# A change to a kernel

A Trainium2 kernel in Tile. Each change is traced through the code before it is run; then its result is given, and at the end why.

## The inputs

From the reference program:

~~~python
D_MODEL = 1024
BATCH = 1
SEQ = 256
DEPTH = 1
CHUNK = 64
GMLP_BLOCK = 128
GMLP_GROUPS = 4
GMLP_WIDTH = D_MODEL
GMLP_GROUP_DIM = GMLP_WIDTH // GMLP_GROUPS
SB_HEADS = 16
SB_HEAD_DIM = 64
SB_WIDTH = SB_HEADS * SB_HEAD_DIM
SB_QBLOCK = 128
D_FF = 2816
N_BRANCHES = 2
D_IN = 2 * GMLP_WIDTH + 3 * SB_WIDTH + N_BRANCHES * D_MODEL
EPS = 1e-6
DEPTH_2 = 2
N_HEADS = 16
HEAD_DIM = D_MODEL // N_HEADS
D_FF_2 = 4 * D_MODEL
N_A_LAYERS = DEPTH_2 // 2
N_B_LAYERS = DEPTH_2 - N_A_LAYERS
MOBA_BLOCK = 256
MOBA_TOPK = 3
MOBA_Q_CHUNK = 16
FOX_Q_BLOCK = 128
RMS_EPS = 1e-6
NEG_INF = -1e30
_drawn_inputs = setup_inputs
def setup_inputs(seed=0):
    out = dict(first_inputs(seed))
    for name, value in second_inputs(seed + 1).items():
        if name != "x":
            out[name + "_2"] = value
    return out
def setup_inputs(seed=0):
    import zlib
    import numpy as np
    out = dict(_drawn_inputs(seed))
    spreads = {}
    factors = {'b_gate': 5.164,
     'gmlp_ln_g': 4.17,
     'gmlp_ln_b': 3.738,
     'ff2_norm': 2.975,
     'attn_norm_2': 8.0,
     'kv_norm_2': 8.0,
     'mlp_norm_2': 3.553,
     'final_norm_2': 2.854}
    for name, (base, spread) in spreads.items():
        noise = np.random.default_rng([zlib.crc32(name.encode()), seed]).standard_normal(out[name].shape)
        drawn = base * np.exp(spread * noise) if base else spread * noise
        out[name] = __import__('jax').numpy.asarray(drawn.astype(out[name].dtype))
    for name, factor in factors.items():
        out[name] = (out[name] * factor).astype(out[name].dtype)
    return out
~~~

## The kernel

This version passes the check below. Parts that the changes do not touch are left out, as marked.

~~~python
from contextlib import ExitStack
import concourse.bass as bass
import concourse.tile as tile
from concourse import mybir
from concourse._compat import with_exitstack
F32 = mybir.dt.float32
F32R = mybir.dt.float32r
BF = mybir.dt.bfloat16
I32 = mybir.dt.int32
AF = mybir.ActivationFunctionType
OP = mybir.AluOpType
AX = mybir.AxisListType
D = 1024
T = 256
DFF = 2816
DFF2 = 4096
EPS = 1e-6
NEG = -1e30
RAW = 6
HI = 5
LO = 4
class Group:
    def __init__(self, ring, srcs, ktiles, xin, tok=False, stagger=0, wide=False):
        self.ring, self.srcs, self.ktiles, self.xin = ring, srcs, ktiles, xin
        self.tok, self.stagger, self.wide = tok, stagger, wide
        self.width = sum(c for _, _, c in srcs)
        self.banks = self.width // (128 if wide else 256)
        self.kph = 1024 // self.width
        self.ps = None
# ... lines 30 to 38 left out
):
    nc = tc.nc
    V, S, PE = nc.vector, nc.scalar, nc.tensor
    consts = ctx.enter_context(tc.tile_pool(name="consts", bufs=1))
    raws = ctx.enter_context(tc.tile_pool(name="raws", bufs=RAW))
    whis = ctx.enter_context(tc.tile_pool(name="whis", bufs=HI))
    wlos = ctx.enter_context(tc.tile_pool(name="wlos", bufs=LO))
    big = ctx.enter_context(tc.tile_pool(name="big", bufs=1))
    tmps = ctx.enter_context(tc.tile_pool(name="tmps", bufs=9))
    smalls = ctx.enter_context(tc.tile_pool(name="smalls", bufs=4))
    psum = ctx.enter_context(tc.tile_pool(name="psum", bufs=4, space=bass.MemoryType.PSUM))
    dram = ctx.enter_context(tc.tile_pool(name="dram", bufs=1, space=bass.MemoryType.DRAM))
    ctx.enter_context(tc.manual_schedule())
    def slot(i, shape, dt=F32, name="slot"):
        return big.tile(shape, dt, name=f"{name}{i}", tag=f"s{i}")
    def temp(dt=F32, name="tmp"):
        return tmps.tile([128, 768], dt, name=name, tag="tmp")
    def bank(ring):
        return psum.tile([128, 512], F32, name=f"ps{ring}", tag=f"ps{ring}")
    def flip(ring):
        return {"A": "B", "B": "A"}[ring]
    def both(ap):
        return ap.rearrange("p a t -> p (a t)")
    def raw32(ap):
        return ap.bitcast(F32)
    def v2(ap):
        return ap.rearrange("p (a b) -> p a b", a=2)
    def bc2(ap):
        return ap[:, None, :].to_broadcast([128, 2, T])
    halves, units, events, before, between = [], [], {}, {}, {}
    def at(u, fn, *a):
        events.setdefault(int(u), []).append((fn, a))
    def pre(u, fn, *a):
        before.setdefault(int(u), []).append((fn, a))
    def mid(u, fn, *a):
        between.setdefault(int(u), []).append((fn, a))
    def add(g):
        g.u0 = len(units)
        hs = []
        for k0 in range(0, g.ktiles, g.kph):
            hs.append(len(halves))
            halves.append((g, k0))
        n = len(hs) - g.stagger
        units.extend((g, [h]) for h in hs[:n])
        if g.stagger:
            units.append((g, hs[n:]))
        g.u1 = len(units) - 1
        return g
    raw_t, hi_t, lo_t = {}, {}, {}
    state = {"hi": 0, "lo": 0, "dma": 0}
    def issue_dma():
# ... lines 90 to 94 left out
        t = raws.tile([128, g.kph, g.width], F32, name="raw", tag="raw")
        raw_t[h] = t
        off = 0
        for i, (ap, c0, cols) in enumerate(g.srcs):
# ... lines 99 to 104 left out
    def split_hi(n):
        while state["hi"] <= min(n, len(halves) - 1):
            h = state["hi"]
            state["hi"] += 1
            hi_t[h] = whis.tile([128, 1024], F32R, name="whi", tag="whi")
            S.activation(hi_t[h], raw_t[h].rearrange("p k c -> p (k c)"), AF.Copy)
    def split_lo(n):
        while state["lo"] <= min(n, len(halves) - 1):
            h = state["lo"]
            state["lo"] += 1
            lo_t[h] = wlos.tile([128, 1024], F32R, name="wlo", tag="wlo")
            V.tensor_sub(lo_t[h], raw_t.pop(h).rearrange("p k c -> p (k c)"), raw32(hi_t[h]))
            issue_dma()
    def unit_mm(u):
# ... lines 119 to 123 left out
        def mm(b, dst, lhsT, rhs, stop):
            PE.matmul(dst, lhsT, rhs, start=not g.started[b], stop=stop, skip_group_check=True)
            g.started[b] = True
        def orders(i):
            return (("hi", "lo") if i % 2 == 0 or u < 4 else ("lo", "hi")) if g.wide else ((0, 1, 2),)
        def ws(h, kl, b, parts=(0, 1, 2), end=True):
            k = halves[h][1] + kl
            last = end and k == g.ktiles - 1
            if g.wide:
# ... lines 133 to 139 left out
                for i in parts if len(parts) == 1 else ():
                    mm(b, g.ps[b][:, T:] if i == 1 else g.ps[b][:, :T], wl if i == 2 else wh,
                       x[:, int(i == 1), :], False)
                return
            for j in range(2):
# ... lines 145 to 151 left out
        def tsm(h, kl, tok, chs, c=slice(0, 512), d=0):
# ... lines 153 to 156 left out
            for w in (hi_t[h], lo_t[h]):
                for ch in chs:
                    col = kl * g.width + ch * 512
                    b = tok * nch + ch + d
                    mm(b, g.ps[b][:, :c.stop - c.start], xh, w[:, col + c.start:col + c.stop], False)
            for ch in chs:
                col = kl * g.width + ch * 512
                b = tok * nch + ch + d
                mm(b, g.ps[b][:, :c.stop - c.start], xl, hi_t[h][:, col + c.start:col + c.stop], last)
        if g.tok:
            nch = g.width // 512
            if len(hs) > 1:
                for b in range(g.banks):
                    n = 1 if b < g.banks - 1 else 2
                    for i in range(n):
                        if i:
                            g.ps.append(bank(flip(g.ring)))
                            g.started.append(False)
                        for h, kl in seq:
                            tsm(h, kl, b // nch, (b % nch,), slice(i * 512 // n, (i + 1) * 512 // n), i)
# ... lines 177 to 180 left out
        elif len(hs) > 1:
            for b in range(g.banks):
                o = orders(u - g.u0 + b)
                for i in o:
                    for h, kl in seq:
# ... lines 186 to 193 left out
        else:
            o = orders(u - g.u0)
            for i in o:
                if u == 1 and i == o[-1]:
# ... lines 198 to 201 left out
    gains0 = tmps.tile([128, 768], F32, name="gains0", tag="tmp")
    V.memset(gains0[:, :128], 0.0)
    jp = consts.tile([128, 128], I32)
    nc.gpsimd.iota(jp, pattern=[[1, 128]], base=0, channel_multiplier=-1)
    ident = consts.tile([128, 128], F32)
    V.tensor_scalar(ident, jp, 0.0, None, op0=OP.is_equal)
    x_in = slot(0, [128, 2, D], name="xin")
    gains = consts.tile([128, 128], F32)
    V.memset(gains, 0.0)
    def rows(ap, r, n, dst=gains, eng=nc.sync):
        eng.dma_start(dst[r:r + n, :128], bass.AP(tensor=ap.tensor, offset=ap.offset, ap=[[128, n], [1, 128]]))
    def load_x(eng, b):
        eng.dma_start(
            x_in[:, :, b * 256:(b + 1) * 256],
            bass.AP(tensor=x.tensor, offset=x.offset + b * 256, ap=[[D, 128], [128 * D, 2], [1, 256]]))
# ... lines 217 to 219 left out
    bs_bc = consts.tile([128, 4, 128], F32)
    w_s = consts.tile([128, 4, 128], F32)
    wf_raw = consts.tile([128, 8, 16], F32)
    bf_col = consts.tile([16, 1], F32)
    def load_consts():
        rows(mix_norm, G_MIX, 8)
        rows(ff2_norm, G_FF2, 8)
        rows(final_norm, G_FIN, 8)
        rows(attn_norm_2, G_AT, 16)
        rows(kv_norm_2, G_KV, 8)
        rows(mlp_norm_2, G_MLP, 16)
        rows(b_gate, G_BG, 16)
        for dst, ap, pat in (
                (w_s, gmlp_w_s, [[128, 128], [128 * 128, 4], [1, 128]]),
                (bs_bc, gmlp_b_s, [[0, 128], [128, 4], [1, 128]]),
                (wf_raw, w_f_2, [[16, 128], [128 * 16, 8], [1, 16]]),
                (bf_col, b_f_2, [[1, 16], [1, 1]])):
            nc.sync.dma_start(dst, bass.AP(tensor=ap.tensor, offset=ap.offset, ap=pat))
    gcol = consts.tile([128, 128], F32)
    gfa = consts.tile([128, 8], F32)
    ones = consts.tile([128, 128], F32)
    V.memset(ones, 1.0)
    eps = consts.tile([128, 1], F32)
    V.memset(eps, EPS)
    one = ones[:, 0:1]
    eps2 = consts.tile([128, 1], F32)
    V.memset(eps2, EPS * EPS)
    xT = consts.tile([128, 8, T], F32)
    identb = consts.tile([128, 128], BF)
    maskS = consts.tile([128, 2, 128], BF)
    maskF = consts.tile([128, 256], BF)
    tri = consts.tile([128, 128], F32R)
    nones = consts.tile([128, 128], F32R)
    dist = consts.tile([128, 384], F32)
    maskA = consts.tile([128, 384], F32)
    wmT = consts.tile([128, 4, 128], F32)
    def late_consts(i):
        if i == 0:
            V.tensor_copy(identb, ident)
            for j in range(2):
                V.tensor_scalar(maskS[:, j, :], jp, 0.0, NEG, op0=OP.is_le, op1=OP.mult)
                V.tensor_scalar(maskF[:, j * 128:(j + 1) * 128], jp, 0.0, NEG, op0=OP.is_gt, op1=OP.mult)
        elif i == 1:
            V.tensor_scalar(tri, jp, 0.0, -1.0, op0=OP.is_le, op1=OP.mult)
            V.tensor_scalar(nones, ones, -1.0, None, op0=OP.mult)
            V.tensor_scalar(dist[:, 256:384], jp, -1.0, None, op0=OP.mult)
            V.tensor_copy(dist[:, 128:256], dist[:, 256:384])
        else:
            V.tensor_scalar(dist[:, 0:128], dist[:, 256:384], 128.0, None, op0=OP.add)
            V.memset(maskA[:, 0:128], 0.0)
            V.tensor_scalar(maskA[:, 128:256], jp, 0.0, NEG, op0=OP.is_gt, op1=OP.mult)
            V.tensor_scalar(maskA[:, 256:384], jp, 0.0, NEG, op0=OP.is_gt, op1=OP.mult)
    def w_s_prep(ring):
        p = bank(ring)
        for g in range(4):
            PE.transpose(p[:, g * 128:(g + 1) * 128], w_s[:, g, :], ident)
        V.tensor_copy(wmT, p.rearrange("p (g t) -> p g t", g=4))
        V.memset(wmT[64:128, :, 0:64], 0.0)
    def hn_tile():
        return [big.tile([128, 8, 2, T], F32R, name="hn", tag="hn")]
    def part(ts, k, i, n=1):
        per = 8 // len(ts) if len(ts) == 1 else 4
        v = ts[k // per][:, k % per:k % per + n, i, :]
        return v if n > 1 else v[:, 0, :]
    def xpair(ts, k):
        per = 8 // len(ts) if len(ts) == 1 else 4
        return ts[k // per][:, k % per]
    def split(hi, lo, src):
        S.activation(hi, src, AF.Copy)
        V.tensor_sub(lo, src, raw32(hi))
    def second(g, p, name="gs"):
        t = v2(temp(name=name)[:, :512])
        for j in range(2):
            S.activation(t[:, j, :], g.ps[2 * p + j][:, T:], AF.Copy)
        return t
    def first(g, p, t):
        for j in range(2):
            V.tensor_add(t[:, j, :], g.ps[2 * p + j][:, :T], t[:, j, :])
    def splits(n0, outs, i):
        for k in (n0, n0 + 1):
            for ts, cols in outs:
                if i == 0:
                    S.activation(part(ts, k, 0), xT[:, k, :], AF.Copy, scale=cols[:, k:k + 1])
                else:
                    V.scalar_tensor_tensor(part(ts, k, 1), xT[:, k, :], cols[:, k:k + 1], raw32(part(ts, k, 0)),
                                           op0=OP.mult, op1=OP.subtract)
    def resid(g, b, alpha, outs):
        xb = xT[:, 2 * b:2 * b + 2, :]
        V.scalar_tensor_tensor(xb, v2(g.ps[b]), alpha, xb, op0=OP.mult, op1=OP.add)
        splits(2 * b, outs, 0)
        splits(2 * b, outs, 1)
    def resid_wide(u, g, p, n0, alpha, outs):
        t = second(g, p, "rs")
        xb = xT[:, n0:n0 + 2, :]
        def add_on():
            V.scalar_tensor_tensor(xb, t, alpha, xb, op0=OP.mult, op1=OP.add)
            for j in range(2):
                V.scalar_tensor_tensor(xb[:, j, :], g.ps[2 * p + j][:, :T], alpha, xb[:, j, :],
                                       op0=OP.mult, op1=OP.add)
        pre(u + 1, add_on)
        mid(u + 1, splits, n0, outs, 0)
        pre(u + 2, splits, n0, outs, 1)
    R = {}
    def squares(half, cols=None):
        sq = []
        for b in (2 * half, 2 * half + 1):
            t = temp(name="sq")
            if cols is None:
                S.activation(v2(t[:, :512]), xT[:, 2 * b:2 * b + 2, :], AF.Square)
            else:
                for j in range(2):
                    k = 2 * b + j
                    S.activation(t[:, j * T:(j + 1) * T], xT[:, k, :], AF.Square, scale=cols[:, k:k + 1])
            sq.append(t[:, :512])
        return sq
    def norm_at(u, ring, two=False, cols=False, fring=None):
        n = 512 if two else T
        gains_of = (None, gcol[:, G_FIN:G_FIN + 8]) if two else (None,)
        def a0():
            R.clear()
            R["acc"] = smalls.tile([128, 2, T], F32, name="acc", tag="acc", bufs=1)
            R["half"] = [squares(0, c) for c in gains_of]
        def a1():
            R["sq"] = [squares(1, c) for c in gains_of]
            for sq in R["half"]:
                V.tensor_add(sq[0], sq[0], sq[1])
        def b(i):
            h, sq = R["half"][i][0], R["sq"][i]
            V.tensor_add(sq[0], sq[0], sq[1])
            V.tensor_add(h, h, sq[0])
            V.tensor_add(R["acc"][:, i, :], h[:, :T], h[:, T:])
        def c():
            p = bank(ring)
            R["p"] = p
            PE.matmul(p[:, :n], ones, both(R["acc"])[:, :n], start=True, stop=True)
            r = smalls.tile([128, T], F32, name="rstd", tag="rstd", bufs=2)
            S.activation(r, p[:, :T], AF.Sqrt, bias=eps, scale=1.0 / D)
            R["r"] = r
        def d():
            r = R["r"]
            V.reciprocal(r, r)
            if not two:
                e(r)
        def d2():
            r = smalls.tile([128, T], F32, name="rstd2", tag="rstd", bufs=2)
            S.activation(r, R["p"][:, :T], AF.Copy, scale=EPS)
            V.tensor_add(r, r, R["p"][:, T:2 * T])
            S.activation(r, r, AF.Sqrt, bias=eps2, scale=1.0 / D)
            V.reciprocal(r, r)
            e(r)
        def d3(ks):
            for k in ks:
                V.scalar_tensor_tensor(xT[:, k, :], xT[:, k, :], gcol[:, G_FIN + k:G_FIN + k + 1], R["r"],
                                       op0=OP.mult, op1=OP.mult)
        def e(r):
            R["bc"] = r
            if cols:
                rq = smalls.tile([128, T], F32, name="rq", tag="rq", bufs=1)
                V.tensor_scalar(rq, r, 0.125, None, op0=OP.mult)
                R["q"] = rq
        def f():
            r = R["bc"]
            p = bank(fring or ring)
            for t in range(2):
                PE.transpose(p[:, t * 128:(t + 1) * 128], r[:, t * 128:(t + 1) * 128], ident)
            rc = smalls.tile([128, 2], F32, name="rcol", tag="rcol", bufs=2)
            V.tensor_copy(rc, p[:, :T].rearrange("p (t c) -> p t c", t=2)[:, :, 0])
            R["col"] = rc
        late = u == 0
        u += 2 * late
        pre(u + 1, a0)
        pre(u + 2, a1)
        mid(u + 2, b, 0)
        if two:
            mid(u + 3, b, 1)
        v = u + 4 if two else u + 3
        at(v, c)
        if two:
            pre(v + 1, d2)
            pre(v + 4, d)
            for i in range(4):
                pre(v + 5 + i, d3, (2 * i, 2 * i + 1))
        else:
            pre(v + 1, d)
        if cols:
            at(v + 3, f)
    def colsof(base, i=0):
        return gcol[:, base + 8 * i:base + 8 * i + 8]
    A, B = "A", "B"
    cur = {}
    def hn_in(k, nt):
        return xpair(cur["hn"], k)
    def fixed_in(name):
        def f(k, nt):
            ts = cur[name]
            assert (id(ts), k) in ready, (name, k)
            return xpair(ts, k)
        return f
    ready = set()
    def hidden(name, slots):
        def mk():
            cur[name] = [slot(i, [128, 4, 2, T], F32R, name=name) for i in slots]
        return mk
    def put_hidden(u, name, nt, src):
        ts = cur[name]
        def lo():
            V.tensor_sub(part(ts, nt, 1, 2), src, raw32(part(ts, nt, 0, 2)))
            ready.update((id(ts), nt + j) for j in range(2))
        S.activation(part(ts, nt, 0, 2), src, AF.Copy)
        pre(u + 1, lo)
    def ffn(ring, name, wg, wu, wd, slots):
        r, lead = ring, None
        for i in range(DFF // 256):
            g = add(Group(r, [(wg, 256 * i, 256), (wu, 256 * i, 256)], 8, hn_in, wide=True))
            if lead is None:
                lead = g
                at(g.u0, hidden(name, slots))
                norm_at(g.u0, flip(r) if g.u0 else r)
            def gate2(g=g):
                g.gate = second(g, 0, "gt")
            def early(g=g):
                first(g, 0, g.gate)
                first(g, 1, g.up)
            def gate1(g=g):
                if g.u0:
                    first(g, 0, g.gate)
                V.tensor_mul(g.gate, g.gate, bc2(R["bc"]))
            def gate0(g=g):
                S.activation(g.gate, g.gate, AF.Silu)
                if g.u0:
                    g.up = second(g, 1, "ut")
            def up2(g=g):
                g.up = second(g, 1, "ut")
            def up1(g=g):
                if g.u0:
                    first(g, 1, g.up)
                V.tensor_mul(g.up, g.up, bc2(R["bc"]))
                V.tensor_mul(g.up, g.up, g.gate)
            def up0(g=g, i=i):
                put_hidden(g.ev + 2, name, 2 * i, g.up)
            g.ev = max(g.u1, lead.u0 + 4 + (lead.u0 == 0))
            if g.u0 == 0:
                at(4, gate2)
                at(4, up2)
                pre(5, early)
            else:
                at(g.ev, gate2)
            pre(g.ev + 1, gate1)
            mid(g.ev + 1, gate0)
            pre(g.ev + 2, up1)
            mid(g.ev + 2, up0)
            r = flip(r)
        return down(r, wd, DFF // 128, fixed_in(name))
    def down(r, w, ktiles, xin, stagger=2):
        return [add(Group((r, flip(r))[i], [(w, 512 * i, 512)], ktiles, xin, stagger=i * stagger, wide=True))
                for i in range(2)]
    at(10, w_s_prep, B)
    for i in range(3):
        at(13 + 2 * i, late_consts, i)
    g1, u1, d1 = ff1_w_gate[0], ff1_w_up[0], ff1_w_down[0]
    ff1 = ffn(A, "ffa", g1, u1, d1, (1, 2, 3, 4, 5, 6))
    def resid_to(gs, alpha, bases, second=(8, 2)):
        outs = []
        def mk():
            cur["hn"] = hn_tile()
            outs.append((cur["hn"], bases[0]()))
        def mk2():
            if len(bases) > 1:
                cur["hn2"] = [slot(i, [128, 4, 2, T], F32R, name="kv") for i in second]
                outs.append((cur["hn2"], bases[1]()))
        at(gs[0].u1, mk)
        at(gs[0].u1, mk2)
        for i in range(4):
            if len(gs) > 1:
                g, p = gs[i // 2], i % 2
                u = g.u1 + p * (1 if g.stagger else 2)
                at(u, lambda u=u, g=g, p=p, i=i: resid_wide(u, g, p, 2 * i, alpha, outs))
            else:
                at(gs[0].u1 + i // 2, lambda i=i: resid(gs[0], i, alpha, outs))
    resid_to(ff1, 0.5, [lambda: colsof(G_MIX)])
    win = w_in[0]
    r = flip(ff1[1].ring)
    gates = []
    for i in range(4):
        gates.append(add(Group(r, [(win, 5120 + i * 512, 512)], 8, hn_in, wide=True)))
        r = flip(r)
    norm_at(gates[0].u0, flip(gates[0].ring), cols=True, fring=gates[0].ring)
    lnp = {}
    def ln_load():
        lnp["t"] = slot(2, [128, 2, D], name="lnp")
        for i, ap in enumerate((gmlp_ln_g, gmlp_ln_b)):
            S.dma_start(lnp["t"][:, i, :], bass.AP(tensor=ap.tensor, offset=ap.offset, ap=[[0, 128], [1, D]]))
    at(gates[0].u0 + 3, ln_load)
    def gate_evac(u, g, q, p):
        i, nt = q // 2, 4 * (q % 2) + 2 * p
        if nt == 0:
            cur["gate", i] = slot((0, 7)[i], [128, 8, T], name="gate")
        t = second(g, p, "gl")
        def g1():
            first(g, p, t)
            V.tensor_mul(t, t, bc2(R["bc"]))
        def g0():
            for j in range(2):
                S.activation(cur["gate", i][:, nt + j, :], t[:, j, :], AF.Sigmoid,
                             bias=gcol[:, G_BG + 8 * i + nt + j:G_BG + 8 * i + nt + j + 1])
        pre(u + 1, g1)
        mid(u + 1, g0)
    for q, g in enumerate(gates):
        for p in range(2):
            u = max(g.u1, gates[0].u0 + 4) + p
            at(u, gate_evac, u, g, q, p)
    gv = add(Group(r, [(win, D, D)], 8, hn_in, tok=True))
    gu = []
    for i in range(2):
        r = flip(r)
        gu.append(add(Group(r, [(win, 512 * i, 512)], 8, hn_in, wide=True)))
    def gv_evac(b):
        if b == 0:
            cur["gv"] = slot(8, [128, 2, D], name="gv")
        t, ch = divmod(b, 2)
        S.activation(cur["gv"][:, t, ch * 512:(ch + 1) * 512], gv.ps[b], AF.Gelu, scale=R["col"][:, t:t + 1])
    def gu_evac(u, b):
        if b == 0:
            cur["u"] = slot(1, [128, 8, T], name="u")
        t = second(gu[b // 2], b % 2, "ul")
        def g1():
            first(gu[b // 2], b % 2, t)
            V.tensor_mul(t, t, bc2(R["bc"]))
        pre(u + 1, g1)
        mid(u + 1, S.activation, cur["u"][:, 2 * b:2 * b + 2, :], t, AF.Gelu)
    def ln_stats():
        mv = smalls.tile([128, 8, 2], F32, name="mv", tag="mv", bufs=1)
        for i in range(8):
            t, g = divmod(i, 4)
            st = smalls.tile([128, 6], F32, name="st", tag="st", bufs=4)
            V.bn_stats(st, cur["gv"][:, t, g * 256:(g + 1) * 256])
            V.bn_aggr(mv[:, i, :], st)
        rs = smalls.tile([128, 8], F32, name="lnr", tag="lnr", bufs=1)
        S.activation(rs, mv[:, :, 1], AF.Sqrt, bias=eps, scale=1.0)
        V.reciprocal(rs, rs)
        lnp["mv"], lnp["rs"] = mv, rs
    def ln_apply(hf, t):
        for g in (2 * hf, 2 * hf + 1):
            i = 4 * t + g
            xg = cur["gv"][:, t, g * 256:(g + 1) * 256]
            V.tensor_scalar(xg, xg, lnp["mv"][:, i, 0:1], lnp["rs"][:, i:i + 1],
                            op0=OP.subtract, op1=OP.mult)
        c = slice(hf * 512, (hf + 1) * 512)
        xt = cur["gv"][:, t, c]
        V.tensor_mul(xt, xt, lnp["t"][:, 0, c])
        V.tensor_add(xt, xt, lnp["t"][:, 1, c])
    SP = r
    def spatial_pe(b):
        p = cur["sp", b] = bank(SP)
        for j in range(2):
            ct = 2 * b + j
            for n in range(2):
                PE.matmul(p[:, (2 * j + n) * 128:(2 * j + n + 1) * 128],
                          cur["gv"][:, n, ct * 128:(ct + 1) * 128], wmT[:, b, :], start=True, stop=True)
    def spatial_evac(u, b):
        if b == 0:
            cur["ya"] = [slot(i, [128, 4, 2, T], F32R, name="ya") for i in (3, 4)]
        t = temp(name="sm")
        V.tensor_add(t[:, :512].rearrange("p (a b) -> p a b", a=4),
                     cur["sp", b].rearrange("p (a b) -> p a b", a=4),
                     bs_bc[:, b, None, :].to_broadcast([128, 4, 128]))
        V.tensor_mul(v2(t[:, :512]), v2(t[:, :512]), cur["u"][:, 2 * b:2 * b + 2, :])
        yh, yl = (part(cur["ya"], 2 * b, i, 2) for i in range(2))
        S.activation(yh, v2(t[:, :512]), AF.Copy)
        mid(u, V.tensor_sub, yl, v2(t[:, :512]), raw32(yh))
    for b in range(4):
        at(gv.u1 + (b + 1) // 2, gv_evac, b)
        at(gu[b // 2].u1 + b % 2, gu_evac, gu[b // 2].u1 + b % 2, b)
    pre(gv.u1 + 4, ln_stats)
    for i in range(4):
        pre(gv.u1 + 5 + i, ln_apply, i // 2, i % 2)
    for b in range(4):
        at(gu[1].u1 + 2 + b, spatial_pe, b)
        pre(gu[1].u1 + 4 + b, spatial_evac, gu[1].u1 + 4 + b, b)
    def qk_evac(u, g, gi, slots):
        qk = slot(slots[gi % 2], [128, 4, 2, T], F32R, name="qk")
        ts = []
        cur.pop(("qk", gi), None)
        for i in range(2):
            t = v2(temp(name="qkt")[:, :512])
            V.tensor_mul(t, v2(g.ps[i]), bc2(R["q"] if i == 0 else R["bc"]))
            S.activation(qk[:, 2 * i], t, AF.Copy)
            ts.append(t)
        def b():
            for i in range(2):
                V.tensor_sub(qk[:, 2 * i + 1], ts[i], raw32(qk[:, 2 * i]))
            cur["qk", gi] = qk
        pre(u + 1, b)
    def v_evac(g, ch, s):
        if ch == 0:
            cur["v"] = slot(s, [128, 2, D], name="v")
        for t in range(2):
            S.activation(cur["v"][:, t, ch * 512:(ch + 1) * 512], g.ps[t], AF.Copy, scale=R["col"][:, t:t + 1])
    def qkv_groups(ring, wq, q0, wk, k0, wv, v0, kin, slots, vslot, wait=0):
        def xin(k, nt):
            return hn_in(k, nt) if nt < 2 else kin(k, nt)
        qs = []
        def qk(gi):
            g = add(Group(ring, [(wq, q0 + 256 * gi, 256), (wk, k0 + 256 * gi, 256)], 8, xin))
            g.ev = max(g.u1, qs[0].u0 + wait + gi if qs else g.u0 + wait)
            at(g.ev, qk_evac, g.ev, g, gi, slots)
            qs.append(g)
        def vg(ch):
            g = add(Group(ring, [(wv, v0 + 512 * ch, 512)], 8, kin, tok=True))
            at(g.u1, v_evac, g, ch, vslot)
            vs.append(g)
# ... lines 631 to 637 left out
        return qs, vs
    def pair_units(qs, vs, step, lag, first=1):
        us = []
        for p in range(8):
            u = max(qs[p // 2].ev + 1, vs[p // 4].u1 + 1 - lag, qs[0].u0 + first)
            if us:
                u = max(u, us[-1] + step)
            us.append(u)
        return us
    def qk_of(p):
        qk = cur["qk", p // 2]
        return [qk[:, i, p % 2, :] for i in range(4)]
    def pv(p, w, hb):
        vv = cur["v"]
        for t, k, c0 in ((0, 0, 0), (1, 0, 128), (1, 1, 256)):
            for h in range(2):
                c = (2 * p + h) * 64
                PE.matmul(hb[t][64 * h:64 * h + 64, 384:512], vv[:, k, c:c + 64],
                          w[:, h * 384 + c0:h * 384 + c0 + 128], start=k == 0, stop=k == t, skip_group_check=True)
    def pv_out(u, p, hb, name):
        ts = cur[name]
        yh, yl = (part(ts, p, i) for i in range(2))
        for t in range(2):
            S.activation(yh[:, t * 128:(t + 1) * 128], hb[t][:, 384:512], AF.Copy)
        def lo():
            for t in range(2):
                V.tensor_sub(yl[:, t * 128:(t + 1) * 128], hb[t][:, 384:512], raw32(yh[:, t * 128:(t + 1) * 128]))
            ready.add((id(ts), p))
        pre(u + 1, lo)
    def scores(banks, c, n, left, right, cl, cr, start):
        for i, j in ((0, 0), (0, 1), (1, 0)):
            for h in range(2):
                rw = slice(64 * h, 64 * h + 64)
                PE.matmul(banks[h][:, c:c + n], left[i][rw, cl:cl + 128], right[j][rw, cr:cr + n],
                          start=start and i + j == 0, stop=i == 1, skip_group_check=True)
    sb = {}
    def stick_1(ring, p):
        qh, ql, kh, kl = qk_of(p)
        hb = [bank(ring), bank(ring)]
        sb[p] = hb
        scores(hb, 0, 256, (kh, kl), (qh, ql), 0, 0, True)
        scores(hb, 256, 128, (kh, kl), (qh, ql), 128, 128, False)
        a = temp(name="za")
        for h in range(2):
            PE.matmul(v2(hb[h])[:, :, 0:128], identb, maskS, start=False, stop=True, skip_group_check=True)
            V.tensor_scalar(a[:, h * 384:h * 384 + 384], hb[h][:, :384], 30.0, None, op0=OP.min)
        sb[p, "a"] = a
    def stick_2(p):
        a = sb[p, "a"]
        S.activation(a, a, AF.Exp)
        S.activation(a, a, AF.Ln, bias=one)
    def stick_2b(p):
        hb = sb[p]
        a = sb[p, "a"]
        for h in range(2):
            ah = a[:, h * 384:h * 384 + 384]
            V.tensor_max(ah, hb[h][:, :384], ah)
        h, l = temp(F32R, name="sph"), temp(F32R, name="spl")
        S.activation(h, a, AF.Copy)
        sb[p, "s"] = (h, l)
    def stick_2c(p):
        h, l = sb[p, "s"]
        V.tensor_sub(l, sb[p, "a"], raw32(h))
# ... lines 701 to 717 left out
    def last_pv(u, name):
        pv(7, sb[7, "w"], sb[7])
        pv_out(u, 7, sb[7], name)
    QR = flip(SP)
# ... lines 722 to 735 left out
    def brA_evac(g, i, b):
        n0 = 4 * i + 2 * b
        ga = cur["gate", 0][:, n0:n0 + 2, :]
        V.tensor_mul(ga, ga, v2(g.ps[b]))
# ... lines 740 to 742 left out
    def brB_evac(banks):
# ... lines 744 to 747 left out
        def lo(i):
            b = banks[i]
            V.tensor_sub(part(mg, 2 * b, 1, 2), ts[i], raw32(part(mg, 2 * b, 0, 2)))
            ready.update((id(mg), 2 * b + j) for j in range(2))
        for i, b in enumerate(banks):
            tv = v2(temp(name="mt")[:, :512])
            V.tensor_mul(tv, cur["gate", 1][:, 2 * b:2 * b + 2, :], v2(brB.ps[b]))
            if i:
                lo(i - 1)
            V.tensor_add(tv, tv, cur["gate", 0][:, 2 * b:2 * b + 2, :])
            S.activation(part(mg, 2 * b, 0, 2), tv, AF.Copy)
            ts.append(tv)
        lo(1)
    at(brB.u1, brB_evac, (0, 1))
    at(brB.u1 + 1, brB_evac, (2, 3))
    wout = down(SP, w_out[0], 8, fixed_in("mg"))
    resid_to(wout, 1.0, [lambda: colsof(G_FF2)])
    ff2 = ffn(flip(wout[1].ring), "ffb", ff2_w_gate[0], ff2_w_up[0], ff2_w_down[0], (5, 6, 7, 8, 0, 1))
    resid_to(ff2, 0.5, [lambda: gfa])
    def soft_1(ring, p, terms, ct=None):
        qh, ql, kh, kl = qk_of(p)
        hb = [bank(ring), bank(ring)]
        sb[p] = hb
        scores(hb, 0, 256, (qh, ql), (kh, kl), 128, 0, True)
        scores(hb, 256, 128, (qh, ql), (kh, kl), 0, 0, False)
        s = temp(name="sc")
        mx = smalls.tile([128, 2, 2], F32, name="mx", tag="mx", bufs=3)
        for h in range(2):
            if ct is not None:
                PE.matmul(hb[h][:, 128:384], identb, maskF, start=False, stop=True, skip_group_check=True)
            ts = terms(2 * p + h)
            for j, (a, b) in enumerate(((0, 256), (256, 384))):
                V.tensor_tensor_reduce(s[:, h * 384 + a:h * 384 + b], hb[h][:, a:b], ts[j], scale=1.0,
                                       scalar=-3e38, op0=OP.add, op1=OP.max, accum_out=mx[:, h, j:j + 1])
        if ct is None:
            V.tensor_scalar(mx, mx, -1.0, None, op0=OP.mult)
        else:
            c = cur["ct"][:, :, 2 * p:2 * p + 2].rearrange("p j h -> p h j")
# ... lines 786 to 788 left out
    def soft_2(p):
        s, mx = sb[p, "s"]
        sm = smalls.tile([128, 4], F32, name="sm", tag="smx", bufs=3)
        V.memset(sm, 0.0)
        cols = ((0, 256), (256, 384), (384, 640), (640, 768))
        for i, (a, b) in enumerate(cols):
            S.activation(s[:, a:b], s[:, a:b], AF.Exp, bias=mx[:, i:i + 1], accum_out=sm[:, i:i + 1])
        sb[p, "m"] = sm
    def soft_2b(p):
        s, sm = sb[p, "s"][0], sb[p, "m"]
        V.reciprocal(sm, sm)
        for i, (a, b) in enumerate(((0, 256), (256, 384), (384, 640), (640, 768))):
            V.tensor_scalar(s[:, a:b], s[:, a:b], sm[:, i:i + 1], None, op0=OP.mult)
    def soft_3(u, p, name):
        hb = sb[p]
        s = sb[p, "s"][0]
        w = temp(name="pw")
        for h in range(2):
            o = h * 384
            PE.transpose(hb[h][:, 0:128], s[:, o + 256:o + 384], ident)
            PE.transpose(hb[h][:, 128:256], s[:, o:o + 128], ident)
            PE.transpose(hb[h][:, 256:384], s[:, o + 128:o + 256], ident)
        if p:
            pv(p - 1, sb[p - 1, "w"], hb)
        for h in range(2):
            S.activation(w[:, h * 384:h * 384 + 384], hb[h][:, :384], AF.Copy)
        if p:
            pv_out(u, p - 1, hb, name)
        sb[p, "w"] = w
    slopes = [2.0 ** (-8.0 * (i + 1) / 16) for i in range(16)]
    def moba_bias(h):
        if h % 5 == 0 and h < 15:
            cur["bias", h // 5] = slot(2 + h // 5, [128, 5, 384], name="bias")
        if h < 15:
            bt = cur["bias", h // 5][:, h % 5, :]
        else:
            bt = cur["bias", 3] = consts.tile([128, 384], F32, name="bias15")
        V.scalar_tensor_tensor(bt, dist, -slopes[h], maskA, op0=OP.mult, op1=OP.add)
    def moba_terms(h):
        bt = cur["bias", h // 5][:, h % 5, :] if h < 15 else cur["bias", 3]
        return bt[:, :256], bt[:, 256:]
    def fox_terms(h):
        ncb = cur["ncb"][h // 8][:, h % 8, :]
        return ncb, ncb[:, :128]
    def soft_attention(qs, vs, ring, name, terms, first, ct=None):
        for p, u in enumerate(pair_units(qs, vs, 2, 2, first)):
            at(u, soft_1, ring, p, terms, ct)
            at(u, soft_2, p)
            (at if any(g.ev == u + 1 for g in qs) else mid)(u + 1, soft_2b, p)
            at(u + 2, soft_3, u + 2, p, name)
        at(u + 3, last_pv, u + 3, name)
    def mlp(ring, name, w, slots):
        r, lead = ring, None
        for i in range(8):
            g = add(Group(r, [(w, 512 * i, 512)], 8, hn_in, wide=True))
            if i == 0:
                at(g.u0, hidden(name, slots))
                norm_at(g.u0, flip(r))
            def evac(u, g, i, p):
                t = second(g, p, "rl")
                def e1():
                    first(g, p, t)
                    V.scalar_tensor_tensor(t, t, 0.0, bc2(R["bc"]), op0=OP.max, op1=OP.mult)
                def e0():
                    S.activation(t, t, AF.Square)
                    put_hidden(u + 1, name, 4 * i + 2 * p, t)
                pre(u + 1, e1)
                mid(u + 1, e0)
            lead = g if i == 0 else lead
            for p in range(2):
                u = max(g.u1, lead.u0 + 4) + p
                at(u, evac, u, g, i, p)
            r = flip(r)
        return r
    for h in range(16):
        at(ff2[0].u0 + 2 + h, moba_bias, h)
    wqkv = moba_w_qkv_2[0]
    r = flip(ff2[1].ring)
    qs, vs = qkv_groups(r, wqkv, 0, wqkv, D, wqkv, 2 * D, hn_in, (1, 7), 0, wait=7)
    norm_at(qs[0].u0, flip(r), two=True, cols=True)
    at(qs[0].u1, hidden("oa", (8, 5)))
    wo = add(Group(r, [(w_o_2[0], 0, D)], 8, fixed_in("oa"), stagger=2))
    soft_attention(qs, vs, flip(r), "oa", moba_terms, 8)
    resid_to([wo], 1.0, [lambda: colsof(G_MLP)])
    r = mlp(flip(r), "ma", w_up_2[0], (2, 3, 4, 0, 1, 6, 7, 5))
    dn = down(r, w_down_2[0], 32, fixed_in("ma"))
    resid_to(dn, 1.0, [lambda: colsof(G_AT, 1), lambda: colsof(G_KV)])
    def kv_in(k, nt):
        return xpair(cur["hn2"], k)
    FR = flip(dn[1].ring)
    FP = flip(FR)
    qs, vs = qkv_groups(FR, fox_w_q_2[0], 0, w_kv_2, 0, w_kv_2, D, kv_in, (0, 1), 6, wait=5)
    norm_at(qs[0].u0, FP, cols=True)
    fx = {}
    def fox_f0():
        fx["wf"] = wf = slot(7, [128, 2, 8, 128], F32R, name="wf")
        nc.gpsimd.memset(raw32(wf), 0.0)
        split(wf[:, 0, :, 0:16], wf[:, 1, :, 0:16], wf_raw)
    def fox_f1():
        wf = fx["wf"]
        p = bank(FP)
        for k in range(8):
            h, l = (kv_in(k, 0)[:, i, :] for i in range(2))
            PE.matmul(p[:, :T], wf[:, 0, k, :], h, start=k == 0, stop=False, skip_group_check=True)
            PE.matmul(p[:, :T], wf[:, 0, k, :], l, start=False, stop=False, skip_group_check=True)
            PE.matmul(p[:, :T], wf[:, 1, k, :], h, start=False, stop=k == 7, skip_group_check=True)
        fx["p"] = p
    def fox_f2():
        fv, av = temp(name="f")[:16, :T], temp(name="fa")[:16, :T]
        V.tensor_mul(fv, fx["p"][:16, :T], R["bc"][:16, :])
        V.tensor_scalar(fv, fv, bf_col[:, 0:1], None, op0=OP.add)
        V.tensor_scalar(av, fv, -30.0, None, op0=OP.max)
        S.activation(av, av, AF.Exp, scale=-1.0)
        S.activation(av, av, AF.Ln, bias=one[:16])
        fx["f"] = fv, av
        fx["cpad"] = cpad = temp(name="cpad")
        nc.gpsimd.memset(cpad[:, :512], 0.0)
    def fox_f3():
        fv, av = fx["f"]
        cpad = fx["cpad"]
        V.scalar_tensor_tensor(fv, av, -1.0, fv, op0=OP.mult, op1=OP.min)
        V.tensor_tensor_scan(cpad[:16, :T], one[:16].to_broadcast([16, T]), fv, 0.0, OP.mult, OP.add)
        V.tensor_scalar(cpad[:16, T:512], cpad[:16, :T], -1.0, None, op0=OP.mult)
    def fox_out():
        fx["d"] = dram.tile([16, T], F32, name="ncd")
        S.dma_start(fx["d"], fx["cpad"][:16, T:512])
        cur["ncb"] = [slot(4, [128, 8, T], name="ncb"), slot(5, [128, 8, T], name="ncb")]
    def fox_f3b():
        cpad = fx["cpad"]
        p = bank(FP)
        for t in range(2):
            PE.transpose(p[:, t * 128:(t + 1) * 128], cpad[:, t * 128:(t + 1) * 128], ident)
        ct = smalls.tile([128, 2, 16], F32, name="ct", tag="ct", bufs=1)
        for t in range(2):
            V.tensor_copy(ct[:, 1 - t, :], p[:, t * 128:t * 128 + 16])
        cur["ct"] = ct
    def fox_f4(j):
        d = fx["d"][4 * j:4 * j + 4, :]
        S.dma_start(cur["ncb"][j // 2][:, 4 * j % 8:4 * j % 8 + 4, :],
                    bass.AP(tensor=d.tensor, offset=d.offset, ap=[[0, 128], [T, 4], [1, T]]))
    u = qs[0].u0
    at(u, fox_f0)
    at(u + 2, fox_f1)
    pre(u + 5, S.preload_act_table_set, "natural_log_exp_and_others")
    pre(u + 5, fox_f2)
    pre(u + 6, fox_f3)
    at(u + 6, fox_out)
    for j in range(4):
# ... lines 937 to 939 left out
    wo = add(Group(FR, [(w_o_2[1], 0, D)], 8, fixed_in("ob"), stagger=2))
    soft_attention(qs, vs, FP, "ob", fox_terms, 12, True)
    resid_to([wo], 1.0, [lambda: colsof(G_MLP, 1)])
    r = mlp(FP, "mb", w_up_2[1], (8, 0, 1, 4, 5, 6, 7, 3))
    last = add(Group(r, [(w_down_2[1], 0, D)], 32, fixed_in("mb"), tok=True, stagger=4))
    fin = {}
    def x_back():
        fin["x"] = slot(2, [128, 2, D], name="xtok")
        gs = big.tile([128, 2, D], F32, name="fings", tag="hn")
        fin["g"], fin["sq"] = gs[:, 0, :], gs[:, 1, :]
        S.dma_start(fin["g"], bass.AP(tensor=final_norm_2.tensor, offset=final_norm_2.offset,
                                      ap=[[0, 128], [1, D]]))
        for b in range(4):
            t, hf = divmod(b, 2)
            p = bank(flip(last.ring))
            for k in range(4):
                PE.transpose(p[:, k * 128:(k + 1) * 128], xT[:, hf * 4 + k, t * 128:(t + 1) * 128], ident)
            V.tensor_copy(fin["x"][:, t, hf * 512:(hf + 1) * 512], p)
    at(last.u0 + 6, x_back)
    def finish():
        sss, rs, ys = [], [], {}
        for t in range(2):
            sss.append(smalls.tile([128, 3], F32, name="ss", tag="ss", bufs=2))
            rs.append(smalls.tile([128, 1], F32, name="fr", tag="fr", bufs=2))
            V.memset(sss[t], 0.0)
        def add(t, hf, part=None):
            n = 512 if part is None else 256
            c = hf * 512 + (part or 0) * n
            xh = fin["x"][:, t, c:c + (n if part else 512)]
            V.tensor_add(xh, xh, last.ps[4][:, :n] if part else last.ps[2 * t + hf])
            xh = fin["x"][:, t, c:c + n]
            S.activation(fin["sq"][:, c:c + n], xh, AF.Square, accum_out=sss[t][:, hf + (part or 0):hf + (part or 0) + 1])
        def gain(t, hf, c=0, n=512):
            if c == 0:
                ys[t, hf] = temp(name="yo")[:, :512]
            o = hf * 512 + c
            V.tensor_mul(ys[t, hf][:, c:c + n], fin["x"][:, t, o:o + n], fin["g"][:, o:o + n])
        def norm(t):
            if t:
                S.activation(rs[t], sss[t][:, 2:3], AF.Sqrt, bias=rs[t], scale=1.0 / D)
            else:
                V.reduce_sum(rs[t], sss[t], axis=AX.X)
                S.activation(rs[t], rs[t], AF.Sqrt, bias=eps, scale=1.0 / D)
        def store(t):
            V.reciprocal(rs[t], rs[t])
            V.tensor_scalar(ys[t, 0], ys[t, 0], rs[t], None, op0=OP.mult)
            c = 320 if t else 0
            if t:
                S.activation(ys[t, 1][:, :c], ys[t, 1][:, :c], AF.Copy, scale=rs[t])
            V.tensor_scalar(ys[t, 1][:, c:], ys[t, 1][:, c:], rs[t], None, op0=OP.mult)
            for hf in range(2):
                (S if t and hf else nc.sync).dma_start(
                    bass.AP(tensor=out.tensor, offset=out.offset + t * 128 * D + hf * 512,
                            ap=[[D, 128], [1, 512]]), ys[t, hf])
# ... lines 994 to 1020 left out
    for _ in range(RAW - 3):
# ... lines 1022 to 1024 left out
    def warm_up(n):
        for _ in range(n):
            PE.transpose(warm[:, :128], ident, ident)
    cur["hn"] = hn_tile()
    xps = {}
    def first_half():
        g = halves[0][0]
        state["hi"] = state["lo"] = 1
        wh, wl = whis.tile([128, 1024], F32R, name="whi", tag="whi"), wlos.tile([128, 1024], F32R, name="wlo", tag="wlo")
        hi_t[0], lo_t[0] = wh, wl
        wh, wl = (t.rearrange("p (k c) -> p k c", c=g.width) for t in (wh, wl))
        w = raw_t.pop(0)
        parts = [slice(i * 128, i * 128 + 128) for i in range(g.banks)]
        return ([lambda c=c: S.activation(wh[:, :, c], w[:, :, c], AF.Copy) for c in parts],
                [lambda c=c: V.tensor_sub(wl[:, :, c], w[:, :, c], raw32(wh[:, :, c])) for c in parts])
    def x_turn(b):
        xps[b] = bank(B)
        for t in range(2):
            for j in range(2):
                k = 2 * b + j
                PE.transpose(xps[b][:, j * T + t * 128:j * T + (t + 1) * 128],
                             x_in[:, t, k * 128:(k + 1) * 128], ident)
# ... lines 1047 to 1069 left out
    def x_keep():
        for b in range(4):
            if b % 2:
                V.tensor_copy(xT[:, 2 * b:2 * b + 2, :], v2(xps[b]))
            else:
                S.activation(xT[:, 2 * b:2 * b + 2, :], v2(xps[b]), AF.Copy)
    def second_chunk():
        split_lo(1)
        x_bank(2)
    def third_chunk():
        split_hi(2)
        split_lo(2)
        x_bank(3)
        split_hi(3)
        split_lo(3)
    for i, fn in ((2, x_keep), (1, third_chunk), (0, second_chunk)):
        events.setdefault(i, []).insert(0, (fn, ()))
    def all_gains():
        p = bank(A)
        PE.transpose(p[:, :128], gains, ident)
        V.tensor_copy(gcol[:, 8:128], p[:, 8:128])
        V.tensor_mul(gfa, gcol[:, G_FIN:G_FIN + 8], gcol[:, G_AT:G_AT + 8])
# ... lines 1092 to 1106 left out
_INS = [
# ... lines 1108 to 1112 left out
_OUTS = [((1, 256, 1024), "float32")]
def kernel(**inputs):
# ... lines 1115 to 1121 left out
    for name in _INS:
        a = _np.ascontiguousarray(inputs[name])
        arrays[f"in_{name}_dram"] = a
        args.append(nc.dram_tensor(f"in_{name}_dram", a.shape, _mybir.dt.from_np(a.dtype), kind="ExternalInput").ap())
    for i, (shape, dtype) in enumerate(_OUTS):
        dt = _mybir.dt.from_np(_np.dtype(dtype))
        args.append(nc.dram_tensor(f"out_{i}_dram", shape, dt, kind="ExternalOutput").ap())
# ... lines 1129 to 1134 left out
~~~

## The check

Each version is built for the chip and then run in the instruction-level simulator with its race detector on. The run must end, and the outputs must be finite and agree with the reference within bounds. A version can fail by a data race, a semaphore race, a deadlock, NaN or inf, wrong values, a read of memory that it has not written, or a refusal by the build. The simulator fills memory that was never written with NaN and refuses most reads of bytes that still belong to an earlier tile. Tile gives a tile its slot at its first write; tiles of one tag take their slots in the order in which the code first writes them, while other ready work may be reordered; a deadlock over slots is found when the kernel is built.

## Change 1, to the kernel above

~~~diff
--- before.py
+++ after.py
@@ -239,6 +239,8 @@
     gfa = consts.tile([128, 8], F32)
     ones = consts.tile([128, 128], F32)
     V.memset(ones, 1.0)
+    nones = consts.tile([128, 128], F32R)
+    V.tensor_scalar(nones, ones, -1.0, None, op0=OP.mult)
     eps = consts.tile([128, 1], F32)
     V.memset(eps, EPS)
     one = ones[:, 0:1]
@@ -249,7 +251,6 @@
     maskS = consts.tile([128, 2, 128], BF)
     maskF = consts.tile([128, 256], BF)
     tri = consts.tile([128, 128], F32R)
-    nones = consts.tile([128, 128], F32R)
     dist = consts.tile([128, 384], F32)
     maskA = consts.tile([128, 384], F32)
     wmT = consts.tile([128, 4, 128], F32)
@@ -261,7 +262,6 @@
                 V.tensor_scalar(maskF[:, j * 128:(j + 1) * 128], jp, 0.0, NEG, op0=OP.is_gt, op1=OP.mult)
         elif i == 1:
             V.tensor_scalar(tri, jp, 0.0, -1.0, op0=OP.is_le, op1=OP.mult)
-            V.tensor_scalar(nones, ones, -1.0, None, op0=OP.mult)
             V.tensor_scalar(dist[:, 256:384], jp, -1.0, None, op0=OP.mult)
             V.tensor_copy(dist[:, 128:256], dist[:, 256:384])
         else:
@@ -332,12 +332,12 @@
                     S.activation(t[:, j * T:(j + 1) * T], xT[:, k, :], AF.Square, scale=cols[:, k:k + 1])
             sq.append(t[:, :512])
         return sq
-    def norm_at(u, ring, two=False, cols=False, fring=None):
+    def norm_at(u, ring, two=False, cols=False, own=False):
         n = 512 if two else T
         gains_of = (None, gcol[:, G_FIN:G_FIN + 8]) if two else (None,)
         def a0():
             R.clear()
-            R["acc"] = smalls.tile([128, 2, T], F32, name="acc", tag="acc", bufs=1)
+            R["acc"] = []
             R["half"] = [squares(0, c) for c in gains_of]
         def a1():
             R["sq"] = [squares(1, c) for c in gains_of]
@@ -347,13 +347,22 @@
             h, sq = R["half"][i][0], R["sq"][i]
             V.tensor_add(sq[0], sq[0], sq[1])
             V.tensor_add(h, h, sq[0])
-            V.tensor_add(R["acc"][:, i, :], h[:, :T], h[:, T:])
+            V.tensor_add(h[:, :T], h[:, :T], h[:, T:])
+            a = temp(F32R, name="acc")
+            S.activation(a[:, :T], h[:, :T], AF.Copy)
+            R["acc"].append((a, h))
+        def b2(i):
+            a, h = R["acc"][i]
+            V.tensor_sub(a[:, T:2 * T], h[:, :T], raw32(a[:, :T]))
         def c():
             p = bank(ring)
             R["p"] = p
-            PE.matmul(p[:, :n], ones, both(R["acc"])[:, :n], start=True, stop=True)
+            for i, (a, _) in enumerate(R["acc"]):
+                for j in range(2):
+                    PE.matmul(p[:, i * T:(i + 1) * T], nones, a[:, j * T:(j + 1) * T], start=i + j == 0, stop=j == 1,
+                              skip_group_check=True)
             r = smalls.tile([128, T], F32, name="rstd", tag="rstd", bufs=2)
-            S.activation(r, p[:, :T], AF.Sqrt, bias=eps, scale=1.0 / D)
+            S.activation(r, p[:, :T], AF.Sqrt, bias=eps, scale=-1.0 / D)
             R["r"] = r
         def d():
             r = R["r"]
@@ -364,7 +373,7 @@
             r = smalls.tile([128, T], F32, name="rstd2", tag="rstd", bufs=2)
             S.activation(r, R["p"][:, :T], AF.Copy, scale=EPS)
             V.tensor_add(r, r, R["p"][:, T:2 * T])
-            S.activation(r, r, AF.Sqrt, bias=eps2, scale=1.0 / D)
+            S.activation(r, r, AF.Sqrt, bias=eps2, scale=-1.0 / D)
             V.reciprocal(r, r)
             e(r)
         def d3(ks):
@@ -379,20 +388,25 @@
                 R["q"] = rq
         def f():
             r = R["bc"]
-            p = bank(fring or ring)
+            p = bank(ring)
             for t in range(2):
                 PE.transpose(p[:, t * 128:(t + 1) * 128], r[:, t * 128:(t + 1) * 128], ident)
             rc = smalls.tile([128, 2], F32, name="rcol", tag="rcol", bufs=2)
             V.tensor_copy(rc, p[:, :T].rearrange("p (t c) -> p t c", t=2)[:, :, 0])
             R["col"] = rc
-        late = u == 0
-        u += 2 * late
-        pre(u + 1, a0)
-        pre(u + 2, a1)
-        mid(u + 2, b, 0)
+        u0 = u
+        if u == 0:
+            u += 1
+            pre(u + 2, a0)
+        else:
+            pre(u + 1, a0)
+        pre(u + 2 + (u == 1), a1)
+        mid(u + 2 + (u == 1), b, 0)
+        pre(u + 3 + (u == 1), b2, 0)
         if two:
             mid(u + 3, b, 1)
-        v = u + 4 if two else u + 3
+            mid(u + 4, b2, 1)
+        v = u0 + 4 + own
         at(v, c)
         if two:
             pre(v + 1, d2)
@@ -402,7 +416,7 @@
         else:
             pre(v + 1, d)
         if cols:
-            at(v + 3, f)
+            at(u0 + 7, f)
     def colsof(base, i=0):
         return gcol[:, base + 8 * i:base + 8 * i + 8]
     A, B = "A", "B"
@@ -434,34 +448,34 @@
             if lead is None:
                 lead = g
                 at(g.u0, hidden(name, slots))
-                norm_at(g.u0, flip(r) if g.u0 else r)
+                norm_at(g.u0, r, own=True)
             def gate2(g=g):
                 g.gate = second(g, 0, "gt")
             def early(g=g):
                 first(g, 0, g.gate)
                 first(g, 1, g.up)
             def gate1(g=g):
-                if g.u0:
+                if g is not lead:
                     first(g, 0, g.gate)
                 V.tensor_mul(g.gate, g.gate, bc2(R["bc"]))
             def gate0(g=g):
                 S.activation(g.gate, g.gate, AF.Silu)
-                if g.u0:
+                if g is not lead:
                     g.up = second(g, 1, "ut")
             def up2(g=g):
                 g.up = second(g, 1, "ut")
             def up1(g=g):
-                if g.u0:
+                if g is not lead:
                     first(g, 1, g.up)
                 V.tensor_mul(g.up, g.up, bc2(R["bc"]))
                 V.tensor_mul(g.up, g.up, g.gate)
             def up0(g=g, i=i):
                 put_hidden(g.ev + 2, name, 2 * i, g.up)
-            g.ev = max(g.u1, lead.u0 + 4 + (lead.u0 == 0))
-            if g.u0 == 0:
-                at(4, gate2)
-                at(4, up2)
-                pre(5, early)
+            g.ev = max(g.u1, lead.u0 + 5)
+            if g is lead:
+                at(g.u0 + 4 - (g.u0 > 0), gate2)
+                at(g.u0 + 4, up2)
+                pre(g.u0 + 5, early)
             else:
                 at(g.ev, gate2)
             pre(g.ev + 1, gate1)
@@ -503,7 +517,7 @@
     for i in range(4):
         gates.append(add(Group(r, [(win, 5120 + i * 512, 512)], 8, hn_in, wide=True)))
         r = flip(r)
-    norm_at(gates[0].u0, flip(gates[0].ring), cols=True, fring=gates[0].ring)
+    norm_at(gates[0].u0, gates[0].ring, cols=True, own=True)
     lnp = {}
     def ln_load():
         lnp["t"] = slot(2, [128, 2, D], name="lnp")
@@ -515,15 +529,18 @@
         if nt == 0:
             cur["gate", i] = slot((0, 7)[i], [128, 8, T], name="gate")
         t = second(g, p, "gl")
+        late = g is gates[0]
         def g1():
             first(g, p, t)
+        def g2():
             V.tensor_mul(t, t, bc2(R["bc"]))
         def g0():
             for j in range(2):
                 S.activation(cur["gate", i][:, nt + j, :], t[:, j, :], AF.Sigmoid,
                              bias=gcol[:, G_BG + 8 * i + nt + j:G_BG + 8 * i + nt + j + 1])
         pre(u + 1, g1)
-        mid(u + 1, g0)
+        pre(u + 1 + late, g2)
+        mid(u + 1 + late, g0)
     for q, g in enumerate(gates):
         for p in range(2):
             u = max(g.u1, gates[0].u0 + 4) + p
@@ -843,17 +860,18 @@
             g = add(Group(r, [(w, 512 * i, 512)], 8, hn_in, wide=True))
             if i == 0:
                 at(g.u0, hidden(name, slots))
-                norm_at(g.u0, flip(r))
+                norm_at(g.u0, r, own=True)
             def evac(u, g, i, p):
                 t = second(g, p, "rl")
+                late = g is lead
                 def e1():
-                    first(g, p, t)
                     V.scalar_tensor_tensor(t, t, 0.0, bc2(R["bc"]), op0=OP.max, op1=OP.mult)
                 def e0():
                     S.activation(t, t, AF.Square)
-                    put_hidden(u + 1, name, 4 * i + 2 * p, t)
-                pre(u + 1, e1)
-                mid(u + 1, e0)
+                    put_hidden(u + 1 + late, name, 4 * i + 2 * p, t)
+                pre(u + 1, first, g, p, t)
+                pre(u + 1 + late, e1)
+                mid(u + 1 + late, e0)
             lead = g if i == 0 else lead
             for p in range(2):
                 u = max(g.u1, lead.u0 + 4) + p
~~~

### Trace

1. The hunks in diff order.
 - `nones` (consts, [128,128] F32R) is allocated and written right after `ones`. Its old allocation and its write in `late_consts(1)` go.
 - `norm_at` takes `own` instead of `fring`. `R["acc"]` becomes a list, and the smalls tag "acc" disappears.
 - `b` makes a `temp(F32R)` high part, and new `b2` makes the low part. `c` issues two matmuls per gain set with `nones`.
 - Two Sqrt scales turn negative.
 - `f` takes `bank(ring)`. The unit numbers of a0, a1, b, b2, c and f are rewritten.
 - ffn: the norm uses the group's own ring, and the lead group's evacuation moves.
 - gates: own ring, with `g2` split from `g1` and delayed for gates[0].
 - mlp: own ring, with `first` split from `e1`, delayed for lead.

2. `nones`: are its bytes there before the first read? `V.memset(ones, 1.0)` is followed by `V.tensor_scalar(nones, ones, -1.0, ...)`, both in the prologue code. The first norm's `c` is at unit 5, and the old write sat at unit 15 (13 + 2*1). The move puts the write before the new reader. The operand form is the old one, SBUF to SBUF, so nothing about it is new. Ordinary Tile dependencies cover both reads.

3. Sign and value. The matmul gives nones.T @ hi + nones.T @ lo = -sum. In `c`, `scale=-1.0 / D` with `bias=eps` gives sqrt(sum/D + eps). With two=True, `d2` forms EPS*p0 + p1, both negative. It is then scaled by -1/D with `eps2` positive, so the argument is positive. No other printed line reads `R["p"]`. No NaN arises from a negative square root.

4. Accumulation flags: can i=1 lose its start or damage i=0? `start=i + j == 0` clears the bits of the whole bank, as the Trainium skill's PSUM page says of `first_mm`. Then (0,1) adds on columns 0:256. (1,0) meets clear bits on columns 256:512 and overwrites, and (1,1) adds. The columns are disjoint, so the two sums stand. The output is 512 fp32 in all, one bank.

5. Operands. `a[:, :T]` is written by ScalarE Copy into F32R, and `a[:, T:2*T]` by `V.tensor_sub(..., raw32(a[:, :T]))`. `split` and `put_hidden` have the same shapes of operation. Stationary and moving operands are both F32R. The tile is 768 wide, so 512 columns fit. Hi plus lo carries the fp32 sum closely, and -1 is exact.

6. Is the low part written before `c` in code order?
 - u0=0: u=1, a0 pre(3), a1 pre(4), b mid(4), b2 pre(5), c at(5).
 - u0>0, single: a0 +1, a1 +2, b mid +2, b2 pre +3, c at +4 or +5.
 - two: b(1) mid +3, b2(1) mid +4, c at +4.

 The last needs mid before at within one unit. The driver loop that runs the three tables is left out. `spatial_evac`, itself a pre, calls `mid(u, ...)` for the same u, which fixes pre before mid. The name `between` and the use of at for finished results fit mid before at. This is the thinnest order in the change, and no printed line contradicts it.

7. The lead group's banks, ffn at u0>0. Width 512 and wide gives banks = 4, so the lead holds all four of psum ring r. kph = 2 gives four units, u0..u0+3. `gate2` at u0+3 and `up2` at u0+4 copy the right halves, and `early` at pre(u0+5) reads the left halves of all four. Then `c` at u0+5 asks for `bank(ring)` with all four released. The ring is next wanted by the third group at u0+8, and `p` dies with the Sqrt of u0+5. No slot cycle.

8. ffn at u0=0: gate2 and up2 at 4, early pre(5), c at(5), d pre(6), ev = 5, gate1 pre(6). `norm_at` is called before `pre(g.ev + 1, gate1)`, so d comes first in the list and `R["bc"]` exists. `g is not lead` is evaluated inside closures after lead was set, and the function never rebinds it.
 For u0>0, d at pre(u0+6) and gate1 at pre(u0+6) keep the same order. The second group has ev = u0+7, after it.

9. gates. gates[0] is evacuated at u0+4 and u0+5. At pre(u0+5) `g1` for p=0 frees banks 0 and 1, and `c` at u0+5 takes one of them. p=1's `first` at pre(u0+6) frees the rest. Could `g2` read `R["bc"]` too early? p=0 runs at pre(u0+6), appended at run time, behind the statically registered d. p=1 runs at pre(u0+7). For q>0 `g1` precedes `g2` in one list. `f` at u0+7 takes a second bank of a freed ring, and gates[2] starts at u0+8. A cycle would need `first` behind `c` for every bank, and it is not.

10. mlp. `late = g is lead` runs inside evac, when lead is the first group. p=0: `first` pre(u0+5), e1 pre(u0+6) after d, e0 mid(u0+6), `put_hidden(u0+6)` with lo at pre(u0+7). p=1 is one later. The middle group i=3 has late False: `first` is appended before `e1` at u+1. The `ready` entries are needed only by the down groups, from u0+32, far later. `first` is the outer function here, as mlp has no such parameter.

11. qkv norms. Fox: c moves from u0+3 to u0+4 and d to pre(u0+5). `fox_f2`, also pre(u+5), is registered after norm_at, and qk_evac begins at u0+5 in at. So `R["bc"]` and `R["q"]` exist. The ring FP holds fox_f1's bank and this one, two of four.
 `f` goes from u0+6 to u0+7, and `v_evac` needs `R["col"]`. The middle of `qkv_groups` is left out. Moba keeps f at u0+7 (old v+3 = u0+4+3), and a value group ending at u0+7 would already have met a missing key there, since its v_evac is registered first. Fox has the same group widths, but its hidden placement is not visible, so a small doubt stays.

12. Temps, 9 slots. Worst case is moba: 4 squares at u0+1 plus one "rs" tile, which `add_on` at pre(u0+1) finishes. At pre(u0+2) 4 more are written, 8 live. b(0) releases two before `a` is taken. After b(1) a0, h1 and a1 are live, h1 until b2(1) and the other two until c. In ffn: a, gate and up, three. In mlp and gates: a plus one. No count reaches ten.
 The 2 KiB "acc" tag of smalls is dropped, so space shrinks.

13. Neighbours. The added PE matmuls read `a`, written by two engines, and Tile places those waits. Reuse of a lead bank follows V's reads of it, again through tile release. The Trainium skill warns of PSUM bank collisions between engines. Its remedy, a bank-wide wait, is what the slot hand-over supplies, since two live tiles never share a bank.

14. Weighing: no fault followed from any step. The riskiest new access is `c` taking a bank of the lead group's own full ring. It is closed by `early` at pre(u0+5) in ffn and by `first` at pre(u0+5) in gates and mlp. What remains is the unseen driver order for b2(1) and the fox value group. The forecast is that the check is passed.

Verdict before the run: it passes the check (chance of passing: 88 in 100).

### Result

The version passed the check. It also gave the right result on a Trainium2 chip.

## Why change 1 passed

A near version deadlocked:

~~~text
DeadlockException: Deadlock detected!
Tile psB_2308 (needed by I-2309, InstMatmult from kernel.py::393) is waiting for a slot of tag 'psB' (without tag= or offset=, a tile's tag is its name) of pool 'psum' (bufs=4); all of that tag's slots are held by psB_2288, psB_2289, psB_2290, psB_2291.
Tile raw_2323 (needed by I-2324, InstDMACopy from kernel.py::100) is waiting for a slot of tag 'raw' (without tag= or offset=, a tile's tag is its name) of pool 'raws' (bufs=6); all of that tag's slots are held by raw_2136, raw_2161, raw_2193, raw_2229, raw_2254, raw_2284.
If the tiles on a line above must be live at the same time, raise bufs= for their tag or give some of them another tag.
[cut]
~~~

From that version to this one:

~~~diff
--- before.py
+++ after.py
@@ -417,5 +417,5 @@
             pre(v + 1, d)
         if cols:
-            at(v + 3, f)
+            at(u0 + 7, f)
     def colsof(base, i=0):
         return gcol[:, base + 8 * i:base + 8 * i + 8]
~~~

The tight place is the norm of the gates. With `norm_at(gates[0].u0, gates[0].ring, cols=True, own=True)`, `f` takes `p = bank(ring)` from the gates' own ring. Each gates group is 512 wide, so it needs four banks, all that `bufs=4` gives a ring, and runs for four units. gates[0] and gates[2] share a ring, and gates[2] starts at u0+8.

`at(u0 + 7, f)` takes its bank after `first` has read gates[0]'s last banks (pre(u0+6)) and before gates[2] begins.

In the near version `v = u0 + 4 + own` is u0+5, so `at(v + 3, f)` lands at u0+8. By then gates[2] holds psB_2288 to psB_2291, and psB_2308, for I-2309, finds no slot. Counted from the hunk header `+388`, line 393 is the `PE.transpose` in `f`, so psB_2308 is `f`'s bank. That the four holders are gates[2]'s banks is likely: flipping from A through eleven ffn groups and the down pair puts gates[0] and gates[2] on ring B. gates[2]'s evacuation comes only from u0+11, and its remaining matmuls sit behind that transpose in TensorE's program order, so no bank is freed. The raw_2323 line is likely a consequence.

The rule, a slot is reused only after its holders are released, comes from the message. The other two `cols=True` norms have own False, so v+3 is already u0+7. That `at` events follow the unit's matmuls is likely; the driver is left out.

The trace in hindsight. The forecast was right. Step 9 decided it: "`f` at u0+7 takes a second bank of a freed ring, and gates[2] starts at u0+8" is the margin that the near version lost.

False in step 9: "A cycle would need `first` behind `c` for every bank". The near version's cycle needs no such thing: gates[2]'s four banks are held while `f`, one unit later, asks for a fifth.

False in step 12: "In ffn: a, gate and up, three". At u0=0, `h` lives until `b2` at pre(5), while gate and up are taken at 4, so four; still under nine.

Step 14 ranks `c` riskiest; the near run shows `f`.

Steps 6 and 11 rested on the left-out driver and `qkv_groups`; the pass settles their doubts for this build.

To carry over. When a helper moves to a PSUM ring whose groups each fill every slot, check each of its allocations, not only the delayed one, against the unit where the next group on that ring starts.
